# A change to a kernel

A Trainium2 kernel in Tile. Each change is traced through the code before it is run; then its result is given, and at the end why.

## The inputs

From the reference program:

~~~python
D_MODEL = 1024
BATCH = 1
SEQ = 512
DEPTH = 1
HEAD_DIM = 64
NSA_HEADS = 8
NSA_KV_HEADS = 2
SWA_HEADS = 8
SWA_KV_HEADS = 2
N_HEADS = NSA_HEADS + SWA_HEADS
MIX_WIDTH = N_HEADS * HEAD_DIM
CMP_LEN = 32
CMP_STRIDE = 16
CMP_HIDDEN = 128
SEL_LEN = 64
N_SEL = 16
NSA_WINDOW = 512
NSA_Q_BLOCK = 64
SWA_WINDOW = 128
SWA_Q_BLOCK = 128
D_FF = 2816
CONV_W = 3
PLE_DIM = 256
RMS_EPS = 1e-6
NEG_INF = -1e30
FORCE_BONUS = 1e6
NSA_Q_W = NSA_HEADS * HEAD_DIM
NSA_KV_W = NSA_KV_HEADS * HEAD_DIM
NSA_GATE_W = 3 * NSA_HEADS
SWA_Q_W = SWA_HEADS * HEAD_DIM
SWA_KV_W = SWA_KV_HEADS * HEAD_DIM
IN_SPLITS = [NSA_Q_W] + [NSA_KV_W] * 6 + [NSA_GATE_W, SWA_Q_W, SWA_KV_W, SWA_KV_W]
IN_WIDTH = sum(IN_SPLITS)
IN_SPLIT_POINTS = [int(v) for v in np.cumsum(IN_SPLITS)[:-1]]
kernel_name = 'hybrid_nsa_swa_sink_convffn_block'
_drawn_inputs = setup_inputs
def setup_inputs(seed: int = 0) -> dict:
    key = jax.random.key(seed)
    ks = jax.random.split(key, 24)
    f32 = jnp.float32
    L = DEPTH
    def nrm(k, shape, scale):
        return jax.random.normal(k, shape, f32) * scale
    def gain(k):
        return 1.0 + 0.02 * jax.random.normal(k, (L, D_MODEL), f32)
    return {
        'x': nrm(ks[0], (BATCH, SEQ, D_MODEL), 1.0),
        'p': nrm(ks[1], (DEPTH, BATCH, SEQ, PLE_DIM), 1.0),
        'attn_pre_g': gain(ks[2]),
        'w_in': nrm(ks[3], (L, D_MODEL, IN_WIDTH), D_MODEL ** -0.5),
        'cmp_pe_k': nrm(ks[4], (L, CMP_LEN, HEAD_DIM), 0.02),
        'cmp_w1_k': nrm(ks[5], (L, CMP_LEN * HEAD_DIM, CMP_HIDDEN), (CMP_LEN * HEAD_DIM) ** -0.5),
        'cmp_w2_k': nrm(ks[6], (L, CMP_HIDDEN, HEAD_DIM), CMP_HIDDEN ** -0.5),
        'cmp_pe_v': nrm(ks[7], (L, CMP_LEN, HEAD_DIM), 0.02),
        'cmp_w1_v': nrm(ks[8], (L, CMP_LEN * HEAD_DIM, CMP_HIDDEN), (CMP_LEN * HEAD_DIM) ** -0.5),
        'cmp_w2_v': nrm(ks[9], (L, CMP_HIDDEN, HEAD_DIM), CMP_HIDDEN ** -0.5),
        'sinks': nrm(ks[10], (L, SWA_HEADS), 1.0),
        'w_o': nrm(ks[11], (L, MIX_WIDTH, D_MODEL), MIX_WIDTH ** -0.5),
        'attn_post_g': gain(ks[12]),
        'mlp_pre_g': gain(ks[13]),
        'w_gate_up': nrm(ks[14], (L, D_MODEL, 2 * D_FF), D_MODEL ** -0.5),
        'conv_w': nrm(ks[15], (L, CONV_W, D_FF), CONV_W ** -0.5),
        'conv_b': nrm(ks[16], (L, D_FF), 0.01),
        'w_down': nrm(ks[17], (L, D_FF, D_MODEL), D_FF ** -0.5),
        'mlp_post_g': gain(ks[18]),
        'w_ple': nrm(ks[19], (L, PLE_DIM, D_MODEL), PLE_DIM ** -0.5),
        'w_ple_gate': nrm(ks[20], (L, D_MODEL, D_MODEL), D_MODEL ** -0.5),
    }
def setup_inputs(seed=0):
    import zlib
    import numpy as np
    out = dict(_drawn_inputs(seed))
    spreads = {}
    factors = {'cmp_pe_k': 8.0,
     'cmp_pe_v': 6.058,
     'attn_post_g': 3.629,
     'mlp_pre_g': 3.42,
     'conv_b': 23.411,
     'mlp_post_g': 18.652}
    for name, (base, spread) in spreads.items():
        noise = np.random.default_rng([zlib.crc32(name.encode()), seed]).standard_normal(out[name].shape)
        drawn = base * np.exp(spread * noise) if base else spread * noise
        out[name] = __import__('jax').numpy.asarray(drawn.astype(out[name].dtype))
    for name, factor in factors.items():
        out[name] = (out[name] * factor).astype(out[name].dtype)
    return out
~~~

## The kernel

This version passes the check below. Parts that the changes do not touch are left out, as marked.

~~~python
from bisect import insort
from contextlib import contextmanager
import numpy as np
import concourse.bass as bass
import concourse.tile as tile
from concourse import mybir
F32 = mybir.dt.float32
F32R = mybir.dt.float32r
I32 = mybir.dt.int32
AF = mybir.ActivationFunctionType
ALU = mybir.AluOpType
P = 128
T = 512
D = 1024
KC = D // P
NFF = 22
NQT = T // P
HD = 64
NCMP = 32
EPS = 1e-6
BIG = 1e34
SLOPES = [float(np.float32(2.0 ** (-(h + 1) / 2.0))) for h in range(16)]
C_GPRE, C_GPOST, C_GMLP, C_GMPOST = 0, 8, 16, 24
C_CW = 32
C_CB = C_CW + 3 * NFF
C_SINK = C_CB + NFF
C_PEK = C_SINK + 8
C_PEV = C_PEK + 16
NCOL = C_PEV + 16
URGENT = -100000
# ... lines 31 to 36 stand in the diff
DIRECT = 3
NB = 4
H = T // 2
HALF = [slice(h * H, (h + 1) * H) for h in range(2)]
TCARGS = dict(schedule_with_timeline_sim=True)
WARM = 9
EARLY = 5
PAIRS = 2
THIRD = (NCMP + 2 * T) // 3
UNITS = 3
SHIFT = {("l", 4): 0.88, ("pe2", 2): -4.0, ("v", 4): 1.95, ("oe", 3): -1.52, ("e", 3): 1.52, ("s", 4): -0.33,
         ("pm", 2): 1.91, ("pn", 2): -0.47, ("g", 4): 1.14, ("oh", 2): 0.97, ("fe", 3): 0.12, ("rc", 3): -1.18,
         ("gc", 2): 1.04, ("m", 4): 0.11, ("n", 4): -2.1}
ORDER = [(k, g, qt) for k in "ns" for g in range(2) for qt in (3, 0, 2, 1)]
PLE_PS = ["mm", "s", "mm", "s", "mm", "s", "o", "s"]
ETAG = ["pt", "u", "u", "u"]
LATE_PS = ["mm", "s", "mm", "s", "s", "mm", "s", "s"]
CYC = ["s", "o", "t", "t", "s", "mm", "s", "mm"]
class Plan:
    LAG = 0.17
    LAGPE = 0.33
    def __init__(self, rooms):
        self.rooms = rooms
        self.ops = {}
        self.users = {}
        self.busy = {p: [] for p in rooms}
    def held(self, room, token):
        self.users[token] = set()
        self.busy[room].append(token)
    def add(self, name, eng, us, rank, f, after=(), take=(), use=(), land=0.0, beside=None):
        assert name not in self.ops, name
        if rank < 100:
            rank += SHIFT.get((name[0], len(name)), 0.0)
        self.ops[name] = (eng, us, rank, f, [a for a in after if a], list(take), land, beside)
        for _, token in take:
            self.users.setdefault(token, set()).add(name)
        for token in use:
            self.users.setdefault(token, set()).add(name)
    def order(self, free):
        ops, done, out, rel = self.ops, {}, [], {}
        todo, uses, then, since, left = {}, {}, {}, {}, {}
        open_ = {t: set(u) for t, u in self.users.items()}
        for t, u in self.users.items():
            for n in u:
                uses.setdefault(n, []).append(t)
        for name, op in ops.items():
            after = set(op[4])
            left[name], since[name] = len(after), 0.0
            for a in after:
                assert a in ops, (name, a)
                then.setdefault(a, []).append(name)
        rank = lambda n: ops[n][2]
        for name in sorted(ops, key=rank):
            if not left[name]:
                todo.setdefault(ops[name][0], []).append(name)
        never = 1e9
        def ready(name):
            t, take = since[name], ops[name][5]
            for room in {r for r, _ in take}:
                k = sum(r == room for r, _ in take)
                ends = sorted(rel.get(x, never) for x in self.busy[room])
# ... lines 98 to 101 left out
        while len(out) < len(ops):
            best = None
            for eng, names in todo.items():
                pick, f = None, free.get(eng, 0.0)
                for name in names:
                    r = ready(name)
                    if r >= never:
                        continue
# ... lines 110 to 116 left out
            assert best, {e: n[:3] for e, n in todo.items()}
            t, name, eng = best
            op = ops[name]
            todo[eng].remove(name)
# ... lines 121 to 124 left out
            out.append((t, name))
            for room, token in op[5]:
                self.busy[room] = [x for x in self.busy[room] if rel.get(x, never) > t] + [token]
            for token in uses.get(name, ()):
                open_[token].discard(name)
                if not open_[token]:
                    rel[token] = max(done[u] + (self.LAGPE if ops[u][0] == "PE" else self.LAG) for u in self.users[token])
            for n in then.get(name, ()):
# ... lines 133 to 135 left out
                if not left[n]:
                    insort(todo.setdefault(e, []), n, key=rank)
        self.done = done
        return out
    def emit(self, **free):
        for _, name in self.order(free):
            self.ops[name][3]()
class Block:
    def __init__(self, tc, io, ctx):
        self.tc = tc
        self.nc = tc.nc
        self.io = io
        en = ctx.enter_context
        self.cp = en(tc.tile_pool(name="const", bufs=1))
        self.up = en(tc.tile_pool(name="u", bufs=1))
        self.wrp = en(tc.tile_pool(name="wr", bufs=2))
        self.rp = en(tc.tile_pool(name="rb", bufs=2))
        self.sp = en(tc.tile_pool(name="s", bufs=4))
        self.tp = en(tc.tile_pool(name="tiny", bufs=2))
        self.dp = en(tc.tile_pool(name="away", bufs=1, space=bass.MemoryType.DRAM))
        self.pp = en(tc.tile_pool(name="ps", bufs=1, space=bass.MemoryType.PSUM))
        self.n = 0
        self.ordered = False
# ... lines 159 to 164 left out
        keep = tc.cur_priority
# ... lines 166 to 169 left out
    def nm(self, s):
        self.n += 1
        return f"{self.phase}_{s}_{self.n}"
    def u(self, shape, dtype=F32, tag="u"):
        return self.up.tile(shape, dtype, tag=tag, name=self.nm("u"), bufs=SLOTS[tag])
    def s(self, shape, dtype=F32, tag="s"):
        return self.sp.tile(shape, dtype, tag=tag, name=self.nm("s"), bufs={"s": 4, "as": 2}[tag])
    def tiny(self, shape, tag, dtype=F32, bufs=2):
        return self.tp.tile(shape, dtype, tag=tag, name=self.nm(tag), bufs=bufs)
    def ps(self, tag):
        bufs = {"mm": 2, "s": 3, "t": 2, "o": 1}[tag]
        return self.pp.tile([P, T], F32, tag=tag, name=self.nm("ps" + tag), bufs=bufs)
    ROT = ["mm", "s", "t", "mm", "s", "t", "s", "o"]
    def weight(self, src, n=1024, hi_by="act", lo="dve", tag="wh", early=False, keep=False):
        nc = self.nc
        raw = self.raw(src, n) if not early else src
        tags = tag if isinstance(tag, tuple) else (tag, tag)
        hi, lw = (self.up.tile([P, n], F32R, tag=t, name=self.nm("wh"), bufs=SLOTS[t]) for t in tags)
        if hi_by == "act":
            h = nc.scalar.activation(hi, raw, AF.Copy)
        else:
            h = nc.vector.tensor_copy(hi, raw)
        eng = nc.vector if lo == "dve" else nc.gpsimd
        l = eng.tensor_sub(lw, raw, hi.bitcast(F32))
        if keep:
            self.tc.keep_in_program_order(h)
            self.tc.keep_in_program_order(l)
        return hi, lw
    def raw(self, src, n=1024, tag="wr"):
        t = (self.wrp.tile([P, n], F32, tag="wr", name=self.nm("wr")) if tag == "wr" else self.u([P, n], F32, tag))
        self.nc.sync.dma_start(t, src)
        return t
    def mm3(self, ps, wt, off, x, start, stop, keep=False):
        mm = self.nc.tensor.matmul
        hi = wt[0][:, off : off + P]
        lo = wt[1][:, off : off + P]
        r = mm(ps, hi, x[:, 0, :], start=start, stop=False)
        if keep or self.ordered:
            self.tc.keep_in_program_order(r)
        mm(ps, lo, x[:, 0, :], start=False, stop=False)
        mm(ps, hi, x[:, 1, :], start=False, stop=stop)
    def gemm_steps(self, ps, wt, xs, start=True, stop=True):
# ... lines 212 to 215 left out
    def gemm(self, *a, **k):
        for _ in self.gemm_steps(*a, **k):
            pass
    def rstd(self, acc, cname, copy=True):
# ... lines 220 to 222 left out
    def rstd_col(self, acc, cname, tag="t"):
        nc = self.nc
        ps = self.ps(tag)
        n = acc.shape[1] // P
        for tb in range(n):
            r = nc.tensor.matmul(ps[:, tb : tb + 1], acc[:, tb * P : (tb + 1) * P], self.ones, start=True, stop=True)
            if tb == 0:
                self.tc.keep_in_program_order(r)
        v = self.tiny([P, n], "rv")
        nc.vector.tensor_scalar(v, ps[:, 0:n], 1.0 / D, EPS, op0=ALU.mult, op1=ALU.add)
        y = self.cp.tile([P, n], F32, name=cname + "c")
        nc.gpsimd.tensor_tensor(y, v, self.mhalf[:, 0:n], op=ALU.pow)
        return y
# ... lines 236 to 247 left out
    def square_acc(self, acc, src, first, last=False, eng=None):
        nc = self.nc
        if first:
            nc.scalar.activation(acc, src, AF.Square)
        else:
            sq = self.s([P, src.shape[1]])
            nc.scalar.activation(sq, src, AF.Square)
            (eng or (nc.vector if last else nc.gpsimd)).tensor_add(acc, acc, sq)
# ... lines 256 to 269 left out
        warm = self.ps("mm")
# ... lines 271 to 307 left out
    def load_x(self):
# ... lines 309 to 312 left out
        acc = self.s([P, T])
        keep = self.tc.keep_in_program_order
        raws = []
        for c in range(KC):
# ... lines 317 to 320 left out
            wr = self.u([P, 408])
            keep(nc.sync.dma_start(wr, self.io["wv"][c]))
            raws.append((xt, wr))
        def squares(c):
            if c == 0:
                keep(nc.scalar.activation(acc, raws[0][0], AF.Square))
            else:
                sq = self.s([P, T])
                keep(nc.scalar.activation(sq, raws[c][0], AF.Square))
                keep(nc.vector.tensor_add(acc, acc, sq))
        for c, (xt, wr) in enumerate(raws):
# ... lines 332 to 349 left out
    def v_natural(self):
# ... lines 351 to 365 left out
        self.gate = self.cp.tile([P, NQT, 24], F32, name="gate")
# ... lines 367 to 380 left out
    def proj(self, wt, f=None):
        nc = self.nc
        ps = self.ps("mm")
# ... lines 384 to 408 left out
    def compress_in(self, w, c_pe):
# ... lines 410 to 412 left out
        wt = self.weight(w)
        ps = self.ps("mm")
# ... lines 415 to 419 left out
        for g in range(2):
            gs = slice(g * 64, g * 64 + 64)
# ... lines 422 to 425 left out
        xs = self.u([P, 2, T], F32R, "pt")
# ... lines 427 to 432 left out
    def compress(self, hi, lo, w1):
# ... lines 434 to 438 left out
        for half in range(2):
            w1t = self.weight(w1[half], early=True)
            for cc in range(4):
                c = half * 4 + cc
                wh, wl = (w[:, cc * 256 : cc * 256 + 256] for w in w1t)
# ... lines 444 to 449 left out
    def compress_hidden(self, rs):
# ... lines 451 to 453 left out
        pt = self.ps("t")
# ... lines 455 to 467 left out
        self.ordered = True
        for _ in self.proj_q(self.proj_weight(f), f):
            pass
        self.ordered = False
# ... lines 472 to 502 left out
    def scale_rows(self, ap, col, gate=1.0):
        self.tc.keep_in_program_order(self.nc.gpsimd.tensor_scalar(ap, ap, col, gate, op0=ALU.mult, op1=ALU.mult))
    def score(self, o, lhs, kh, kl):
        keep = self.tc.keep_in_program_order
        keep(self.nc.tensor.matmul(o, lhs, kh, start=True, stop=False))
        keep(self.nc.tensor.matmul(o, lhs, kl, start=False, stop=True))
    def soft(self, dst, src, bias, slope, first, out):
        self.tc.keep_in_program_order(self.nc.vector.tensor_tensor_reduce(
            dst, src, bias, op0=ALU.add, op1=ALU.min, scale=slope, scalar=first, accum_out=out))
    def exp(self, p, nm, sm):
        self.tc.keep_in_program_order(self.nc.scalar.activation(p, p, AF.Exp, bias=nm, scale=-1.0, accum_out=sm))
    def plan_units(self, plan, qready):
        nc, a = self.nc, plan.add
        keep = self.tc.keep_in_program_order
# ... lines 517 to 519 left out
        units = ORDER
        self.mixt = [None] * 4
        group = [[] for _ in range(4)]
        for i, (kind, g, qt) in enumerate(units):
# ... lines 524 to 544 left out
            def begin(f, phase=phase):
# ... lines 546 to 550 left out
            if kind == "n":
# ... lines 552 to 558 left out
                for r in range(4):
                    x = S + r / 4
                    f = 2 * g + r // 2
                    def scores(r, b, seg, u=u, kh=kh, kl=kl, f=f, qt=qt, first=tile_p, small=small):
# ... lines 563 to 566 left out
                        ps = u["ps", r, b] = self.ps("s")
                        k0, w, m = seg
                        if m == 1:
                            ks = [t.rearrange("p a n -> p (a n)")[:, k0 : k0 + w] for t in (kh, kl)]
                            o = ps[:, :w]
                        else:
                            ks = [t[:, :, k0 : k0 + w] for t in (kh, kl)]
# ... lines 574 to 587 left out
                    for b, pieces in enumerate(where):
                        d0 = 0
                        for e, (sb, c0, w) in enumerate(pieces):
                            last = e == len(pieces) - 1
# ... lines 592 to 633 left out
                blocks = [(b, kb) for b in range(2) for kb in range(qt + 1)] + [(2, 0)]
            else:
# ... lines 636 to 649 left out
                            u["ps", r // 2] = self.ps("s")
# ... lines 651 to 670 left out
                blocks = [(0, b) for b in range(n // P)]
            nb = len(blocks)
            u["left"] = 2 * nb - (kind == "n")
            for j, (b, kb) in enumerate(blocks):
# ... lines 675 to 680 left out
                def turn(j=j, b=b, kb=kb, u=u, per=per, kind=kind):
                    pt = u["pt", j] = self.ps("t")
# ... lines 683 to 685 left out
                    for r in range(4):
                        if kind == "s":
                            src = u["pk", 0][:, r, kb * P : (kb + 1) * P]
                        else:
                            src = u["pk", r // per][:, r % per, b, kb * P : (kb + 1) * P]
                        keep(nc.tensor.transpose(pt[:, r * P : (r + 1) * P], src, self.ident))
                def high(j=j, u=u):
                    t = u["t", j] = self.u([P, 2, T], F32R, "pt")
                    keep(nc.scalar.activation(t[:, 0, :], u["pt", j], AF.Copy))
                def low(j=j, u=u):
                    t = u["t", j]
                    keep(nc.vector.tensor_sub(t[:, 1, :], u["pt", j], t[:, 0, :].bitcast(F32)))
# ... lines 698 to 711 left out
                    keep(nc.vector.tensor_sub(place(r, True, t), u["pt", j][32 * r : 32 * r + 32, :P], place(r, False, t).bitcast(F32)))
# ... lines 713 to 736 left out
            products = [n for n in plan.ops if n[0] == "v" and n[1] == i]
# ... lines 738 to 745 left out
                keep(nc.vector.tensor_add(u["of"][e * 64 : e * 64 + 64], pr[:, :, e, :], ur[:, :, e, :]))
# ... lines 747 to 752 left out
                keep(nc.gpsimd.tensor_sub(d[1], u["of"], d[0].bitcast(F32)))
# ... lines 754 to 766 left out
    def plan_projections(self, plan, order, due, given):
        nc, io, a = self.nc, self.io, plan.add
        keep = self.tc.keep_in_program_order
        ready = {}
        for n, f in enumerate(order):
            z = {"w": given.get(f)}
            rank = 1000 + 10 * n
            def load(f=f, z=z):
                z["raw"] = self.wrp.tile([P, D], F32, tag="wr", name=self.nm("wr"))
                keep(nc.sync.dma_start(z["raw"], io["win"][f]))
            def high(z=z):
                z["w"] = [self.u([P, D], F32R, "wh") for _ in range(2)]
                keep(nc.scalar.activation(z["w"][0], z["raw"], AF.Copy))
            def low(z=z):
                keep(nc.gpsimd.tensor_sub(z["w"][1], z["raw"], z["w"][0].bitcast(F32)))
# ... lines 782 to 784 left out
                    z["ps"] = self.ps("mm")
                self.mm3(z["ps"], z["w"], c * P, self.xg[c], c == 0, c == KC - 1, keep=True)
            def finish(part, f=f, z=z):
                self.phase = "fill"
                if part == 0:
                    z["v"] = self.s([P, T])
                    if f == 8:
                        keep(nc.vector.tensor_mul(z["v"], z["ps"], self.r1b))
                    else:
                        keep(nc.vector.scalar_tensor_tensor(z["v"], z["ps"], self.qscale[:, f : f + 1], self.r1b,
                                                            op0=ALU.mult, op1=ALU.mult))
                elif part == 1:
                    z["t"] = self.u([P, 2, T], F32R, "tt")
                    keep(nc.scalar.activation(z["t"][:, 0, :], z["v"], AF.Copy))
                else:
                    keep(nc.gpsimd.tensor_sub(z["t"][:, 1, :], z["v"], z["t"][:, 0, :].bitcast(F32)))
            def move(m, f=f, z=z):
                t = z["t"]
                if f == 8:
                    g, part, half = m // 4, m // 2 % 2, m % 2
                    d, x = self.ks[part][half * 64 : half * 64 + 64, g, :], t[g * 64 : g * 64 + 64, part, :]
                else:
                    if m == 0:
                        self.q[f] = self.u([P, 2, T], F32R)
                    half, part = ((0, 0), (0, 1), (1, 1), (1, 0))[m]
# ... lines 810 to 820 left out
            for c in range(KC):
                last = c == KC - 1
# ... lines 823 to 834 left out
    def plan_out(self, plan, mixed):
        nc, io, a = self.nc, self.io, plan.add
        keep = self.tc.keep_in_program_order
        self.mo = []
        self.x1 = []
        z = {}
        def load(c, half):
            t = z["raw", c, half] = self.wrp.tile([P, 4 * P], F32, tag="wr", name=self.nm("wr"))
            keep(nc.sync.dma_start(t, io["wo"][c][:, half * 4 * P : half * 4 * P + 4 * P]))
        def high(c, half, tag):
            t = z["w", c, half] = [self.u([P, 4 * P], F32R, tag) for _ in range(2)]
            keep(nc.scalar.activation(t[0], z["raw", c, half], AF.Copy))
        def low(c, half, eng):
            hi, lo = z["w", c, half]
            keep(eng.tensor_sub(lo, z["raw", c, half], hi.bitcast(F32)))
# ... lines 850 to 852 left out
                z["ps", c, first] = self.ps(tag)
# ... lines 854 to 859 left out
        def out(c, first):
            if first == 0 and c % 2 == 0:
                self.mo.append(self.u([P, 2, T]))
            m = self.mo[c // 2][:, c % 2, :]
            if first == 0:
                keep(nc.scalar.activation(m, z["ps", c, 0], AF.Copy))
            else:
                keep(nc.vector.tensor_add(m, m, z["ps", c, first]))
# ... lines 868 to 872 left out
            keep((nc.vector if c > 5 else nc.gpsimd).tensor_add(z["sq", 0], z["sq", 0], z["sq", c]))
        for c in range(KC):
            for half in range(2):
# ... lines 876 to 879 left out
                wt = [("owt", c, half, i) for i in range(2)]
# ... lines 881 to 885 left out
                for ks in groups:
                    first, last = ks[0], ks[-1]
# ... lines 888 to 905 left out
    def plan_norm(self, plan, z):
        nc, io, a = self.nc, self.io, plan.add
        keep = self.tc.keep_in_program_order
        mm = nc.tensor.matmul
        phase = "r2"
        at = slice
# ... lines 912 to 916 left out
        def load(key, src, room):
            t = self.wrp.tile([P, D], F32, tag="wr", name=self.nm("wr")) if room == "wr" else self.u([P, D], F32, room)
            z["raw", key] = t
            if len(src.shape) == 3:
                t = t.rearrange("p (a t) -> p a t", a=2)
            keep(nc.sync.dma_start(t, src))
        def high(key, tags):
            z["w", key] = [self.u([P, D], F32R, t) for t in tags]
            keep(nc.scalar.activation(z["w", key][0], z["raw", key], AF.Copy))
        def low(key, eng):
            keep(eng.tensor_sub(z["w", key][1], z["raw", key], z["w", key][0].bitcast(F32)))
# ... lines 928 to 932 left out
        for n, (key, src, room, tags, rank) in enumerate(parts):
            early = room == "u"
# ... lines 935 to 939 left out
        def back(j):
            self.x1.append(self.u([P, 2, T], F32, "p"))
            keep(nc.sync.dma_start(self.x1[j], io["xT"][:, 2 * j : 2 * j + 2, :]))
# ... lines 943 to 946 left out
        def ple(i):
            ps = z["ple", i] = self.ps(PLE_PS[i])
            wh, wl = z["w", f"ple{i // 4}"]
# ... lines 950 to 1004 left out
        def last():
            self.acc3 = self.s([P, T])
            keep(nc.vector.tensor_add(self.acc3, self.mo[0][:, 0, :], self.mo[0][:, 1, :]))
        def products(c, part):
            if c == 0 and part == 0:
                self.pss = [self.ps(t) for t in ("s", "mm", "s", "mm")]
            x = self.h2[c][:, part, :]
            for i, ps in enumerate(self.pss):
                for k in range(2 - part):
                    keep(mm(ps, z["w", f"up{i}"][k][:, c * P : c * P + P], x, start=c + part + k == 0, stop=c == KC - 1 and part == 1))
# ... lines 1015 to 1035 left out
    def attention(self):
        io = self.io
# ... lines 1038 to 1044 left out
        self.kn = [[self.u([P, 2, NCMP + T], F32R, "kn") for i in range(2)] for g in range(2)]
# ... lines 1046 to 1058 left out
        self.ks = [self.u([P, 2, T], F32R) for _ in range(2)]
        plan = Plan({"p": 6, "P": 3, "ps": 3, "pt": 2, "po": 1, "mm": 2, "wr": 2, "wh": 6, "tt": 2, "s": 4, "as": 2, "un": UNITS, "u": 26, "kn": 4, "pair": PAIRS})
# ... lines 1061 to 1073 left out
        for i, (kind, _, qt) in enumerate(ORDER):
# ... lines 1075 to 1087 left out
        plan.emit(PE=0.0, SP=-8.0, DVE=2.0, ACT=1.0, POOL=-1.0)
    def norm_half(self, h, r, g, mo, x1, hs):
        nc = self.nc
        keep = self.tc.keep_in_program_order
# ... lines 1092 to 1110 left out
    def back(self, d, tag):
        t = self.u(list(d.shape), F32, tag)
        self.nc.sync.dma_start(t, d)
        return t
# ... lines 1115 to 1148 left out
    def token_sums(self):
        nc = self.nc
        Q = KC // 2
# ... lines 1152 to 1154 left out
        for p in range(Q):
# ... lines 1156 to 1165 left out
            tiles = [self.u([P, 2, T], F32R) for _ in range(4)]
# ... lines 1167 to 1173 left out
        self.x1 = [self.away(x) for x in self.x1]
    def up_rest(self, pending):
        nc, io = self.nc, self.io
        self.phase = "strassen"
        keep = self.tc.keep_in_program_order
        mm = nc.tensor.matmul
        vec, act = nc.vector, nc.scalar
        Q, W = KC // 2, D // 2
        sub, add = vec.tensor_sub, vec.tensor_add
        plan = []
        at = lambda t, f: plan.append((t, len(plan), f))
        start, base = {}, 0.0
        js = range(NPLAIN, NFF)
# ... lines 1187 to 1189 left out
        w, st = {}, {}
        def bank():
            self.nps += 1
            return self.ps(CYC[(self.nps - 1) % 8])
        def load(j):
            w[j] = x = {"m": []}
            for i in range(2):
                t = self.u([P, D], F32, "tt") if i else self.wrp.tile([P, D], F32, tag="wr", name=self.nm("wr"))
                keep(nc.sync.dma_start(t, io["gu"][2 * j + i]))
                x["m"].append(t)
        def high(j, k, src, tags):
            hi, lo = (self.u([P, D], F32R, t) for t in tags)
            w[j][k] = (hi, lo, src)
            keep(act.activation(hi, src, AF.Copy))
        def low(j, k):
            hi, lo, src = w[j][k]
            keep(sub(lo, src, hi.bitcast(F32)))
        def sums(j, n):
            m0, m1 = w[j]["m"]
            if n == 0:
                w[j]["s13"] = self.u([P, D], F32, "pt")
                keep(add(w[j]["s13"][:, :W], m1[:, :W], m1[:, W:]))
            s13 = w[j]["s13"]
            if n == 1:
                w[j]["s24"] = self.u([P, D], F32, "tt")
                keep(sub(w[j]["s24"][:, :W], s13[:, :W], m0[:, :W]))
            if n == 2:
                keep(sub(w[j]["s24"][:, W:], m0[:, W:], w[j]["s24"][:, :W]))
            if n == 3:
                keep(sub(s13[:, W:], m0[:, :W], m1[:, :W]))
# ... lines 1220 to 1225 left out
        def product(j, n):
# ... lines 1227 to 1231 left out
            if k < 3:
                hi, lo = (t[:, i * W : i * W + W] for t in w[j][k][:2])
# ... lines 1234 to 1236 left out
            for p in range(Q):
                x = self.ht[p][b]
                o = slice(p * P, p * P + P)
                r = mm(ps, hi[:, o], x[:, 0, :], start=fresh and p == 0, stop=False, skip_group_check=not fresh)
                if p == 0:
                    keep(r)
                mm(ps, lo[:, o], x[:, 0, :], start=False, stop=False, skip_group_check=not fresh)
                mm(ps, hi[:, o], x[:, 1, :], start=False, stop=p == Q - 1, skip_group_check=not fresh)
        def evict(j, n):
            z = st[j]
            a = self.am[j % 2]
            if n == 0:
                z["s"] = self.sp.tile([P, H], F32, tag="s1", name=self.nm("s1"), bufs=2)
                keep(act.activation(z["s"], z["p"][0], AF.Copy))
                z["e"] = self.s([P, 2, H], tag="as")
            if n in (1, 3):
                keep(act.activation(z["e"][:, n // 2, :], z["p"][0], AF.Copy))
            if n == 2:
                keep(add(a[:, 2 : 2 + H], z["s"], z["p"][1]))
            if n == 4:
                keep(add(z["e"][:, 1, :], z["e"][:, 1, :], z["p"][2]))
            if n == 6:
                keep(add(a[:, 2 + H :], z["e"][:, 0, :], z["p"][2]))
        def plain(j, i):
            ps = bank()
            st[j]["p"].append(ps)
            self.ordered = True
            self.gemm(ps, w[j][i][:2], self.hn)
            self.ordered = False
        def conv(j, n):
            a, z = self.am[j % 2], st[j]
# ... lines 1268 to 1271 left out
            elif n < 3:
                keep(vec.scalar_tensor_tensor(z["c"], a[:, 2 - n : T + 2 - n], wk(2 - n), z["c"], op0=ALU.mult,
                                              op1=ALU.add))
            else:
                keep(act.activation(z["c"], z["c"], AF.Gelu_apprx_tanh))
        def finish(j):
            z = st[j]
            y = self.y_room(j)
            if j in SEVEN:
                for i, u in enumerate((z["p"][0], z["e"][:, 1, :])):
                    t = slice(i * H, i * H + H)
                    keep(vec.tensor_mul(y[:, t], z["c"][:, t], u))
            else:
                keep(vec.tensor_mul(y, z["p"][1], z["c"]))
        G = 1.44
        j = NPLAIN - 1
        st[j] = {"p": pending}
        at(-5.2, lambda j=j: keep(vec.tensor_mul(self.am[j % 2][:, 2:], pending[0], self.r3)))
        at(-4.6, lambda j=j: conv(j, 0))
        at(-4.0, lambda j=j: conv(j, 1))
        at(-3.35, lambda j=j: conv(j, 2))
        at(-2.7, lambda j=j: conv(j, 3))
        at(-2.0, lambda j=j: nc.gpsimd.tensor_mul(st[j]["c"], st[j]["c"], self.r3))
        at(0.3, lambda j=j: finish(j))
        for j in js:
            b = start[j] - (10.5 if j == NPLAIN else start[j] - start[j - 1])
            t = start[j]
            at(b - 7.0, lambda j=j: load(j))
            st[j] = {"p": []}
            if j in SEVEN:
                at(b - 1.0, lambda j=j: sums(j, 0))
                at(b - 0.4, lambda j=j: sums(j, 1))
                at(b + 0.2, lambda j=j: sums(j, 2))
                at(b + 0.8, lambda j=j: sums(j, 3))
                at(b + 0.4, lambda j=j: high(j, 0, w[j]["m"][0], ("wh", "wh")))
                at(b + 1.4, lambda j=j: low(j, 0))
                at(b + 1.85, lambda j=j: last_high(j))
                at(b + 2.55, lambda j=j: last_low(j))
                at(b + 2.9, lambda j=j: high(j, 1, w[j]["s24"], ("p", "p")))
                at(b + 3.95, lambda j=j: low(j, 1))
                at(b + 4.7, lambda j=j: high(j, 2, w[j]["s13"], ("p", "pt")))
                at(b + 6.75, lambda j=j: low(j, 2))
                late = G if j - 1 in SEVEN else 0.0
                end = 7 if j + 1 in SEVEN else 6
                for n in range(7):
                    s = t + G * (0, 1, 2, 3, 4, 5, 0)[n] + (late if n in (1, 2, 3, 4, 5) else 0.0)
                    if n == 6:
                        s = start.get(j + 1, base) + (G if j + 1 in SEVEN else -0.01)
                    at(s, lambda j=j, n=n: product(j, n))
                    at(s + G + (-0.02 if n == 0 and late == 0.0 else 0.2), lambda j=j, n=n: evict(j, n))
                at(s + G + 0.95, lambda j=j: conv(j, 0))
                at(s + G + 2.2, lambda j=j: conv(j, 1))
                at(s + G + 2.85, lambda j=j: conv(j, 2))
                at(s + G + 3.5, lambda j=j: conv(j, 3))
                at(s + G + 5.0, lambda j=j: finish(j))
            else:
                for i in range(2):
                    at(b + 2.0 + 3 * i, lambda j=j, i=i: high(j, i, w[j]["m"][i], ("wh", "wh") if i else ("p", "p")))
                    at(b + 3.0 + 3 * i, lambda j=j, i=i: low(j, i))
                    at(t + 5.44 * i, lambda j=j, i=i: plain(j, i))
                at(t + 5.64, lambda j=j: keep(act.activation(self.am[j % 2][:, 2:], st[j]["p"][0], AF.Copy)))
                at(t + 6.2, lambda j=j: conv(j, 0))
                at(t + 6.8, lambda j=j: conv(j, 1))
                at(t + 7.45, lambda j=j: conv(j, 2))
                at(t + 8.1, lambda j=j: conv(j, 3))
                at(t + 11.1, lambda j=j: finish(j))
        for t, _, f in sorted(plan, key=lambda x: x[:2]):
            f()
    def mlp_up(self):
        self.phase = "mlpup"
        nc, io = self.nc, self.io
        am = self.u([P, 2, T + 2], F32, "kn")
# ... lines 1344 to 1347 left out
        ROT = self.ROT
        pss = self.pss
        raws = []
        for i in range(2):
            raws.append(self.u([P, D], F32, "p"))
            self.load_late(raws[i], io["gu"][NB + 2 + i])
        ahead = [self.weight(io["gu"][NB + i], keep=True) for i in range(2)]
        ahead += [self.weight(r, early=True) for r in raws]
        y3 = self.rstd_col(self.acc3, "r3")
        tiles = [(j, i) for j in range(NB // 2, NPLAIN) for i in range(2)]
        self.yf = []
        pp = {}
        sums = self.token_sums()
        for n, (j, i) in enumerate(tiles):
            wt = ahead.pop(0) if ahead else self.weight(io["gu"][2 * j + i])
            ps = self.ps(CYC[n % 8])
            self.ordered = n < 4
            self.gemm(ps, wt, self.h2)
            self.ordered = False
            pp[j, i] = ps
            if n == 0:
                self.r3 = self.rstd_row(y3, "r3")
                for k in range(NB // 2):
                    self.mlp_tile(k, pss[2 * k], pss[2 * k + 1])
            if i == 1 and j < NPLAIN - 1:
                self.mlp_tile(j, pp[j, 0], pp[j, 1])
            if i == 1 and j >= NPLAIN - 5:
                next(sums, None)
        self.nps = len(tiles)
        self.up_rest([pp[j, i] for i in range(2)])
        self.phase = "mlpup"
        for j in range(DIRECT, NFF):
            self.split_y(j, self.yf[(j - DIRECT) // 2][:, (j - DIRECT) % 2, :])
    def mlp_down(self):
# ... lines 1382 to 1436 stand in the diff
        run(first, 2)
        self.gate_half(0, range(3, 5))
        r = self.rstd_row(y, "r4b", copy=False, tag="o")
        run(first, 2)
        second = self.norm_half(1, r, C_GMPOST, yo, self.x1, self.x2)
        run(second, KC + 1)
        self.gate_half(0, range(5, KC))
        self.gate_half(1, range(KC))
    def gate_half(self, h, cs):
        for k in cs:
            for i in range(NB):
                self.mm3(self.pss[i][:, HALF[h]], self.pgw[i], k * P, self.x2[k][:, :, HALF[h]], k == 0, k == KC - 1,
                         keep=True)
    def ple_gate(self):
        self.phase = "plegate"
        nc, io = self.nc, self.io
        ahead = {c: self.weight(io["wpg"][c], keep=True) for c in (NB, NB + 1)}
        for c in range(KC):
            if c < NB:
                ps = self.pss[c]
            else:
                wt = ahead.get(c) or self.weight(io["wpg"][c])
                ps = self.ps(self.ROT[(c + 1) % 8])
                self.gemm(ps, wt, self.x2)
            s = self.s([P, T])
            nc.scalar.activation(s, ps, AF.Sigmoid)
            nc.vector.tensor_mul(s, s, self.e[c // 2][:, c % 2, :])
            o = self.s([P, T])
            nc.vector.tensor_add(o, s, self.x1[c // 2][:, c % 2, :])
# ... lines 1466 to 1469 left out
        self.tc.cur_priority = LATE
        self.mlp_up()
        self.mlp_down()
        self.ple_gate()
def build(tc, io):
    from contextlib import ExitStack
    with ExitStack() as ctx:
        Block(tc, io, ctx).run()
def tiles(w):
    k, f = w.shape
    return np.ascontiguousarray(w.reshape(k // P, P, f // P, P).transpose(2, 1, 0, 3).reshape(f // P, P, k))
def layout(a):
    x = a["x"][0]
    w = a["w_in"][0]
    chunked = lambda m: np.ascontiguousarray(m.T.reshape(-1, P, T).transpose(1, 0, 2))
    colmat = lambda v: v.reshape(-1, P).T
    pe = lambda p: p.reshape(2, KC, P).transpose(2, 1, 0).reshape(P, 16)
    cols = np.concatenate([
        colmat(a["attn_pre_g"][0]), colmat(a["attn_post_g"][0]), colmat(a["mlp_pre_g"][0]), colmat(a["mlp_post_g"][0]),
        a["conv_w"][0].reshape(3, NFF, P).transpose(2, 1, 0).reshape(P, 3 * NFF), colmat(a["conv_b"][0]),
        np.broadcast_to(a["sinks"][0], (P, 8)), pe(a["cmp_pe_k"][0]), pe(a["cmp_pe_v"][0]),
    ], axis=1)
    win = tiles(np.concatenate([w[:, 0:512], w[:, 1304:1816], w[:, 1816:1944], w[:, 768:896], w[:, 1024:1152],
                                w[:, 512:640], w[:, 640:768]], axis=1))
    wv = np.concatenate([w[:, 896:1024], w[:, 1152:1280], w[:, 1944:2072], w[:, 1280:1304]], axis=1)
# ... lines 1495 to 1507 stand in the diff
    import concourse.bacc as _bacc
    from concourse.bass_utils import run_bass_kernel_spmd as _run
    data = layout({k: np.asarray(v) for k, v in inputs.items()})
    nc = _bacc.Bacc("TRN2", target_bir_lowering=False, num_devices=1, dynamic_dma_scratch_size=1024)
    arrays, io = {}, {}
    for name, a in data.items():
        arrays[f"in_{name}_dram"] = a
        io[name] = nc.dram_tensor(f"in_{name}_dram", a.shape, mybir.dt.from_np(a.dtype), kind="ExternalInput").ap()
    io["out"] = nc.dram_tensor("out_0_dram", (D, T), F32, kind="ExternalOutput").ap()
    with tile.TileContext(nc, **TCARGS) as tc:
        build(tc, io)
    r = _run(nc, [arrays], core_ids=[0])
    return np.ascontiguousarray(r.results[0]["out_0_dram"].T)[None]
~~~

## The check

Each version is built for the chip and then run in the instruction-level simulator with its race detector on. The run must end, and the outputs must be finite and agree with the reference within bounds. A version can fail by a data race, a semaphore race, a deadlock, NaN or inf, wrong values, a read of memory that it has not written, or a refusal by the build. The simulator fills memory that was never written with NaN and refuses most reads of bytes that still belong to an earlier tile. Tile gives a tile its slot at its first write; tiles of one tag take their slots in the order in which the code first writes them, while other ready work may be reordered; a deadlock over slots is found when the kernel is built. The race detector takes semaphore waits and drains, with what follows from them, as order. Queue order serves between TensorE's matmuls and transposes, except in the row-tile case below; on another engine it does not order a compute instruction's write after an earlier compute instruction's read, whatever the distance. It also counts as data races, when nothing orders them, two engines on one PSUM bank and 32-partition quadrant, reads included; two matmuls from different row tiles of one tiling mode into one bank and quadrant; and two Pool instructions in which different Q7 cores both read or both write the same 16 partitions, the cores being counted from each operand's start partition. A wait on an engine's compute instruction covers its earlier compute instructions. Most reads of SBUF or PSUM bytes last written under another tensor's name are refused, padding included.

## Change 1, to the kernel above

~~~diff
--- before.py
+++ after.py
@@ -31,6 +31,8 @@
 FILL = 100000
 LATE = 200000
 SLOTS = {"u": 26, "kn": 4, "p": 6, "pt": 3, "tt": 2, "wh": 6}
+TTAG = ["p"] * 4 + ["kn", "tt", "pt"] + ["u"] * 5
+PLAIN = [0, 1, 2, *range(15, NFF)]
 YTAG = ["kn"] * 3 + ["tt"] + ["p"] * 2 + ["pt"] * 2 + ["u"] * 14
 NPLAIN = 8
 SEVEN = range(9, NFF)
@@ -1382,55 +1384,221 @@
         self.phase = "mlpdown"
         nc, io = self.nc, self.io
         acc = self.s([P, T])
-        yo = [self.u([P, 2, T]) for _ in range(4)]
+        yo = [self.u([P, 2, T])]
         ks = [range(0, 8), range(8, 16), range(16, NFF)]
         self.pgw = []
-        for c in range(KC):
-            m = yo[c // 2][:, c % 2, :]
-            wts = []
-            if c < KC - 1:
-                ps = self.ps(self.ROT[c % 8])
-                for k in ks:
-                    wt = self.weight(io["down"][c][:, k.start * P : k.stop * P], len(k) * P)
-                    self.gemm(ps, wt, [self.y[j] for j in k], k.start == 0, k.stop == NFF)
-                if c == 3:
-                    self.x1 = [self.back(x, "p") for x in self.x1]
-                    self.e = [self.back(x, t) for x, t in zip(self.e, ("pt", "u", "u", "u"))]
-                if 2 <= c < 5:
-                    self.pgw.append(self.weight(io["wpg"][c - 2], tag=("u", "u", ("kn", "tt"))[c - 2]))
-                nc.vector.tensor_copy(m, ps)
-                self.square_acc(acc, m, c == 0)
-        c = KC - 1
+        for c in range(2):
+            m = yo[0][:, c, :]
+            ps = self.ps("tt"[c])
+            for k in ks:
+                wt = self.weight(io["down"][c][:, k.start * P : k.stop * P], len(k) * P)
+                self.gemm(ps, wt, [self.y[j] for j in k], k.start == 0, k.stop == NFF)
+            nc.vector.tensor_copy(m, ps)
+            self.square_acc(acc, m, c == 0)
+        self.down_pairs(acc, yo)
+    def down_pairs(self, acc, yo):
+        nc, io = self.nc, self.io
         keep = self.tc.keep_in_program_order
-        wts = [self.weight(io["down"][c][:, k.start * P : k.stop * P], len(k) * P) for k in ks]
-        raw = self.raw(io["wpg"][3])
-        def last(h, js, ps):
+        mm = nc.tensor.matmul
+        vec, act = nc.vector, nc.scalar
+        sub, add = vec.tensor_sub, vec.tensor_add
+        W = 2 * P
+        G, X = 14 * 0.36, 15 * 0.227
+        plan = []
+        at = lambda t, f: plan.append((t, len(plan), f))
+        plain = [self.y[j] for j in PLAIN]
+        yt, w, st = {}, {}, [{} for _ in range(3)]
+        halves = lambda x: x.rearrange("p (a t) -> p a t", a=2)
+        def token(t, n):
+            if n == 0:
+                b = self.yf[t].rearrange("p a (b t) -> p (a b) t", b=2)
+                x = self.u([P, 4, H], F32)
+                keep(sub(x[:, 0:2, :], b[:, 1:4:2, :], b[:, 0:2, :]))
+                keep(sub(x[:, 2, :], b[:, 3, :], x[:, 0, :]))
+                keep(sub(x[:, 3, :], b[:, 2, :], x[:, 2, :]))
+                yt[t] = [x]
+                return
+            i = n - 1
+            d = self.u([P, 2, T], F32R, TTAG[2 * t + i])
+            v = yt[t][0][:, 2 * i : 2 * i + 2, :].rearrange("p a t -> p (a t)")
+            keep(act.activation(d[:, 0, :], v, AF.Copy))
+            keep(sub(d[:, 1, :], v, d[:, 0, :].bitcast(F32)))
+            yt[t].append(d)
+            if i == 1:
+                tiles = [self.y[DIRECT + 2 * t + i] for i in range(2)] + yt[t][1:]
+                yt[t] = [x[:, :, i * H : i * H + H] for x in tiles for i in range(2)]
+        def load(u, src, n=D):
+            w[u] = {"raw": self.wrp.tile([P, n], F32, tag="wr", name=self.nm("wr"))}
+            keep(nc.sync.dma_start(w[u]["raw"], src))
+        def high(u, key="raw", n=D, tags=("wh", "wh")):
+            z = w[u]
+            z[key, 0], z[key, 1] = (self.u([P, n], F32R, t) for t in tags)
+            keep(act.activation(z[key, 0], z[key][:, :n], AF.Copy))
+        def low(u, key="raw", n=D):
+            z = w[u]
+            keep(sub(z[key, 1], z[key][:, :n], z[key, 0].bitcast(F32)))
+        def sums(u, n):
+            z = w[u]
+            a = [z["raw"][:, i * W : i * W + W] for i in range(4)]
+            if n == 0:
+                z["sum"] = self.u([P, D], F32)
+            q = [z["sum"][:, i * W : i * W + W] for i in range(4)]
+            if n == 0:
+                keep(add(q[0], a[3], a[2]))
+            if n == 1:
+                keep(sub(q[1], q[0], a[0]))
+            if n == 2:
+                keep(sub(q[2], a[0], a[3]))
+            if n == 3:
+                keep(sub(q[3], a[1], q[1]))
+        def products(c, g, part):
+            z = w[c, g]
+            if g == 0 and part == 0:
+                st[c]["z"] = [self.ps(t) for t in (["t", "t", "mm", "mm"] if c == 2 else "ssso")]
+            key = ("raw", "sum")[part]
+            todo = (((0, 0, 2, 0), (1, 2, 0, 0), (2, 7, 1, 0)), ((1, 6, 2, 1), (2, 5, 3, 0), (0, 4, 1, 1), (3, 3, 0, 1)))[part]
+            for i, b, bank, half in todo:
+                o = st[c]["z"][bank][:, HALF[half]]
+                for k in range(2):
+                    x = yt[2 * g + k][b]
+                    m = slice(i * W + k * P, i * W + k * P + P)
+                    keep(mm(o, z[key, 0][:, m], x[:, 0, :], start=g + k == 0, stop=False, skip_group_check=True))
+                    mm(o, z[key, 1][:, m], x[:, 0, :], start=False, stop=False, skip_group_check=True)
+                    mm(o, z[key, 0][:, m], x[:, 1, :], start=False, stop=g == 2 and k == 1, skip_group_check=True)
+        def rest(c, i, k):
+            z = st[c]
+            if k == 0:
+                z["x", i] = self.ps("mm")
+            self.ordered = True
+            wt = w[c, "x", i, k]
+            for n in range(5):
+                self.mm3(z["x", i], (wt["raw", 0], wt["raw", 1]), n * P, plain[5 * k + n], k + n == 0, k + n == 5)
+            self.ordered = False
+        def blocks(c, n):
+            z = st[c]["z"]
+            if n == 0:
+                while len(yo) <= c + 1:
+                    yo.append(self.u([P, 2, T]))
+                st[c]["q"] = self.s([P, T])
+                st[c]["s"] = self.sp.tile([P, H], F32, tag="s1", name=self.nm("s1"), bufs=2)
+                keep(act.activation(st[c]["s"], z[2][:, :H], AF.Copy))
+                keep(act.activation(st[c]["q"][:, :H], z[2][:, :H], AF.Copy))
+            m, q, s = yo[c + 1], st[c]["q"], st[c]["s"]
+            if n == 1:
+                keep(add(s, s, z[2][:, H:]))
+                keep(add(q[:, H:], s, z[1][:, H:]))
+            if n == 2:
+                keep(add(s, s, z[3][:, :H]))
+                keep(add(m[:, 0, :], q, z[0]))
+            if n == 3:
+                keep(add(halves(m[:, 1, :]), s[:, None, :].broadcast_to([P, 2, H]), halves(z[1])))
+        def finish(c, i):
+            m = yo[c + 1][:, i, :]
+            keep(add(m, m, st[c]["x", i]))
+            sq = self.s([P, T])
+            keep(act.activation(sq, m, AF.Square))
+            keep(nc.gpsimd.tensor_add(acc, acc, sq))
+        units, t = [], 0.0
+        xs = lambda c: [(c, "x", i, k) for i in range(2) for k in range(2)]
+        gs = lambda c: [(c, g, part) for g in range(3) for part in range(2)]
+        for u in xs(0) + gs(0) + xs(1) + gs(1) + gs(2) + xs(2):
+            units.append((u, t))
+            t += X if u[1] == "x" else G * (3 / 7, 4 / 7)[u[2]]
+        when = dict(units)
+        begin = [t for _, t in units]
+        for n, (u, t) in enumerate(units):
+            b = begin[n - 2] if n > 1 else -8.0 + 3.0 * n
+            early = min(b - 5.5, t - 9.0)
+            if u[1] == "x":
+                at(early, lambda u=u: load(u, io["dnx"][u[0]][u[2]][u[3]], 5 * P))
+                at(b + 0.3, lambda u=u: high(u, "raw", 5 * P))
+                at(b + 0.9, lambda u=u: low(u, "raw", 5 * P))
+                if u[0] < 2:
+                    at(t, lambda u=u: rest(u[0], u[2], u[3]))
+                    if u[3] == 1:
+                        c, i = u[0], u[2]
+                        at(max(t + X + 0.2, when[c, 2, 1] + G * 4 / 7 + 2.0 + i), lambda c=c, i=i: finish(c, i))
+                continue
+            c, g, part = u
+            v = (c, g)
+            if part == 0:
+                at(early, lambda v=v: load(v, io["dn2"][v[0]][v[1]]))
+                at(b + 0.3, lambda v=v: high(v, "raw", 3 * W))
+                at(b + 1.0, lambda v=v: low(v, "raw", 3 * W))
+                for i in range(4):
+                    at(b + 1.2 + 0.01 * i, lambda v=v, i=i: sums(v, i))
+            else:
+                at(b + 0.3, lambda v=v: high(v, "sum"))
+                at(b + 1.25, lambda v=v: low(v, "sum"))
+            at(t, lambda u=u: products(*u))
+            if g == 2 and part == 1:
+                for i in range(4):
+                    at(t + G * 4 / 7 + 0.2 + 0.4 * i, lambda c=c, i=i: blocks(c, i))
+        for t in range(6):
+            for n in range(3):
+                at(-10.0 + 3.0 * t + 0.8 * n, lambda t=t, n=n: token(t, n))
+        def fetch(n):
+            if n < 4:
+                self.x1[n] = self.back(self.x1[n], "p")
+            else:
+                self.e[n - 4] = self.back(self.e[n - 4], ("pt", "u", "u", "u")[n - 4])
+        z = when[2, 0, 0]
+        for n in range(8):
+            at(z + G + 0.5 + 1.5 * n, lambda n=n: fetch(n))
+        def gate(n, k):
+            u = ("g", n)
+            if k == 0:
+                load(u, io["wpg"][n])
+            if k == 1:
+                high(u, tags=(("u", "u"), ("u", "u"), ("kn", "tt"), ("wh", "wh"))[n])
+            if k == 2:
+                low(u)
+                self.pgw.append((w[u]["raw", 0], w[u]["raw", 1]))
+        x = when[2, "x", 0, 0]
+        for n in range(3):
+            at(x + 0.5 + 3 * n, lambda n=n: gate(n, 0))
+            at(x + 6.0 + 2.5 * n, lambda n=n: gate(n, 1))
+            at(x + 7.0 + 2.5 * n, lambda n=n: gate(n, 2))
+        for t, _, f in sorted(plan, key=lambda x: x[:2]):
+            f()
+        c = 2
+        load(("g", 3), io["wpg"][3])
+        def last(h, i, ps, js=range(10)):
             for j in js:
-                self.mm3(ps, wts[j // 8], j % 8 * P, self.y[j][:, :, HALF[h]], j == 0, j == NFF - 1, keep=True)
-        def out(h, ps):
-            m = yo[c // 2][:, c % 2, HALF[h]]
+                wt = w[2, "x", i, j // 5]
+                self.mm3(ps, (wt["raw", 0], wt["raw", 1]), j % 5 * P, plain[j][:, :, HALF[h]], j == 0, j == 9, keep=True)
+        def out(h, i, ps):
+            m = yo[c + 1][:, i, HALF[h]]
+            keep(add(m, m, ps))
             sq = self.s([P, H])
-            keep(nc.scalar.activation(sq, ps, AF.Square))
-            keep(nc.vector.tensor_copy(m, ps))
+            keep(act.activation(sq, m, AF.Square))
             a = acc[:, HALF[h]]
-            keep(nc.vector.tensor_add(a, a, sq))
-            return a
-        ps0, ps1 = (self.ps(t)[:, HALF[h]] for h, t in enumerate(("s", "mm")))
-        last(0, range(NFF), ps0)
-        a0 = out(0, ps0)
-        last(1, range(5), ps1)
-        y = self.rstd_col(a0, "r4a")
-        last(1, range(5, 10), ps1)
+            return lambda: keep(add(a, a, sq))
+        p00, p01, p10, p11 = (self.ps(t)[:, HALF[h]] for t, h in (("s", 0), ("s", 0), ("s", 1), ("o", 1)))
+        last(0, 0, p00)
+        f0 = out(0, 0, p00)
+        last(0, 1, p01)
+        f1 = out(0, 1, p01)
+        f0()
+        f1()
+        last(1, 0, p10, range(5))
+        y = self.rstd_col(acc[:, HALF[0]], "r4a")
+        last(1, 0, p10, range(5, 10))
+        f0 = out(1, 0, p10)
         r = self.rstd_row(y, "r4a", copy=False)
-        self.pgw.append(self.weight(raw, early=True, keep=True))
-        last(1, range(10, NFF), ps1)
+        gate(3, 1)
+        gate(3, 2)
+        last(1, 1, p11)
         self.phase = "norm"
         self.x2 = []
         run = lambda gen, n: [next(gen, None) for _ in range(n)]
         first = self.norm_half(0, r, C_GMPOST, yo, self.x1, self.x2)
         run(first, 4)
-        a1 = out(1, ps1)
-        self.pss = [self.ps(t) for t in ("s", "s", "s", "mm")]
+        f1 = out(1, 1, p11)
+        f0()
+        f1()
+        a1 = acc[:, HALF[1]]
+        self.pss = [self.ps(t) for t in ("s", "s", "mm", "mm")]
         run(first, 1)
         self.gate_half(0, range(0, 3))
         y = self.rstd_col(a1, "r4b")
@@ -1495,13 +1663,20 @@
     wv = wv.reshape(KC, P, 408)
     w1 = lambda m: m.reshape(2, 2, 4, P, P).transpose(1, 3, 2, 0, 4).reshape(2, P, 1024)
     gu = tiles(a["w_gate_up"][0])
+    down = tiles(a["w_down"][0]).reshape(KC, P, NFF, P)
+    pairs = down[2:].reshape(3, 2, P, NFF, P)
+    cut = pairs[:, :, :, DIRECT : DIRECT + 12].reshape(3, 2, P, 3, 2, 2, P)
+    dn2 = np.stack([cut[:, 0, :, :, :, 0], cut[:, 0, :, :, :, 1], cut[:, 1, :, :, :, 1], cut[:, 1, :, :, :, 0]], axis=3)
+    dn2 = dn2.transpose(0, 2, 1, 3, 4, 5).reshape(3, 3, P, 8 * P)
+    dnx = pairs[:, :, :, PLAIN].reshape(3, 2, P, 2, 5 * P).transpose(0, 1, 3, 2, 4)
     gu = np.stack([gu[:NFF], gu[NFF:]], axis=1).reshape(2 * NFF, P, D)
     wple = tiles(a["w_ple"][0]).reshape(2, 4, P, 256).transpose(0, 2, 1, 3).reshape(2, P, 1024)
     k2, v2 = a["cmp_w2_k"][0], a["cmp_w2_v"][0]
     r = {
         "xT": chunked(x), "pT": chunked(a["p"][0, 0]), "cols": cols, "win": win, "wv": wv,
         "w1k": w1(a["cmp_w1_k"][0]), "w1v": w1(a["cmp_w1_v"][0]), "w2": np.concatenate([k2, k2, v2], axis=1),
-        "wo": tiles(a["w_o"][0]), "gu": gu, "down": tiles(a["w_down"][0]), "wple": wple, "wpg": tiles(a["w_ple_gate"][0]),
+        "wo": tiles(a["w_o"][0]), "gu": gu, "down": down[:2].reshape(2, P, NFF * P), "dn2": dn2, "dnx": dnx,
+        "wple": wple, "wpg": tiles(a["w_ple_gate"][0]),
     }
     return {k: np.ascontiguousarray(v) for k, v in r.items()}
 def kernel(**inputs):
~~~

### Trace

1. Hunks in order.
   - Constants: `TTAG` gives the twelve token-combination tiles their tags (four "p", one each of "kn", "tt" and "pt", five "u"). `PLAIN` lists the ten feature tiles outside 3..14. `SLOTS` is unchanged, with `"wh": 6`.
   - `mlp_down`: only output tiles 0 and 1 keep the direct GEMM, in two "t" banks.
   - `down_pairs` (new): output pairs c = 0..2, each with seven half-width products over three groups g. They accumulate in four banks `z` ("ssso", or "t","t","mm","mm" for c = 2). Plain remainders `rest` use "mm" banks and "wh" weights.
   - Tail: pair 2's remainder is computed by `last(h, i, ps, js)` from `w[2, "x", i, j // 5]`, followed by norm and gate.
   - Host layout: `down` is cut to two tiles; `dn2` [3,3,P,1024] and `dnx` [3,2,2,P,640] are new.

2. Host shapes. `down[2:]` has six tiles and reshapes to (3,2,P,22,P). `DIRECT : DIRECT + 12` is 3..14, reshaped to (3,2,2) blocks: three groups, two blocks, two tiles. After the stack the axes are c, P, g, 4, 2, P, and `transpose(0, 2, 1, 3, 4, 5)` puts g before P, so the result is (3,3,P,1024). `PLAIN` has 3 + 7 = 10 entries, so `dnx` rows are 640 wide, which matches `load(u, ..., 5 * P)`. These shapes agree.

3. Token sums. Does `token` read each `yf` tile's right blocks? `yf[t]` covers tiles 3+2t and 4+2t; its rearranged axis is tile-by-half, four blocks of 256. `x[:, 0:2]` takes second half minus first half for both tiles; blocks 2 and 3 are filled from what is already written. All four are written before `act.activation(d[:, 0, :], v, ...)`. `yt[t]` ends with eight views: four from `y`, four from `yt`. The indices 0, 2, 4, 5, 6, 7, 3 used by `products` all exist.

4. Vector operands. `add(q[:, H:], s, z[1][:, H:])` and `add(halves(m[:, 1, :]), s..., halves(z[1]))` each have one PSUM input, as does `add(m, m, ps)`. The Trainium skill allows at most one PSUM tensor input on VectorE. `nc.gpsimd.tensor_add(acc, acc, sq)` touches SBUF only. These operands are legal.

5. Tags other than "wh". "p": two `YTAG` slots plus four from `TTAG` make six, and the `x1` fetches begin at `z + G + 0.5`, after both parts of group 0 of c = 2, which are the last readers of the four. "kn" is 3 + 1 = 4, "tt" is 1 + 1 = 2, "pt" is 2 + 1 = 3. "u": fourteen from `YTAG`, five from `TTAG`, four `yo`, so 23 of 26; token's scratch `x`, the sums, three of the `e` fetches and gates 0 and 1 take "u" tiles too. The tags of the `yf` tiles are not printed. For the tail, `gate` 2 uses ("kn","tt") after the group-1 tiles have been read. No cycle shows here.

6. PSUM bits: can the two halves of one bank share `start=g + k == 0`? Take bank 2.
   - Group 0, part 0, entry (0,0,2,0): half 0, k = 0, start=True, then five more matmuls accumulate.
   - Group 0, part 1, entry (1,6,2,1): half 1 of the same bank, k = 0, start=True.
   - By the Trainium skill's PSUM page, a first matmul clears the written-bits over the whole 2 KiB bank in the quadrants it writes; M is 128, so that is all four.
   - Group 1, part 0, half 0: start=False with bits clear, so its first matmul overwrites the group-0 sum.

   Banks 0 and 1 follow the same course, half 1 being started in part 1. `skip_group_check=True` does not remove the clearing. So group 0's first-half products in three banks are lost for every pair. The values stay finite and wrong, provided the run is reached.

7. "wh" slots: how many tiles are alive at the tail? `high(u, key="raw", n=D, tags=("wh", "wh"))` takes two per call. In the unit loop, `at(b + 0.3, lambda u=u: high(u, "raw", 5 * P))` has no condition on c; `rest` is under `if u[0] < 2`. So `xs(2)` = (2,x,0,0), (2,x,0,1), (2,x,1,0), (2,x,1,1) makes 4 × 2 = 8 tiles, none of which is read anywhere in the plan.

8. Run the last units against six slots. Earlier product weights are released by `products` on TensorE. (2,x,0,0) then holds slots 1 and 2, (2,x,0,1) holds 3 and 4, (2,x,1,0) holds 5 and 6. `high` for (2,x,1,1) needs two more. A 640-wide tile still takes a whole slot of its tag, so no packing makes room. `gate` 0, 1 and 2 use other tags and free none.

9. Who frees a slot? The readers are the `last` calls, issued after the plan:
   - `last(0, 0, p00)` reads (2,x,0,0) and (2,x,0,1), but does not finish with them.
   - `last(0, 1, p01)` reads (2,x,1,0) for j = 0..4 and (2,x,1,1) for j = 5..9.
   - `last(1, 0, p10, range(5))` is the final reader of (2,x,0,0).
   - `last(1, 0, p10, range(5, 10))` is the final reader of (2,x,0,1).
   - `last(1, 1, p11)` is the final reader of (2,x,1,0).

   So the earliest release is after `last(1, 0, p10, range(5))`. It passes `keep=True` to `mm3`, which pins the first matmul of each step with `keep_in_program_order(r)`. That puts it behind `last(0, 1, p01)` on TensorE.

10. Close the circle. `last(0, 1, p01)` at j = 5 waits for the hi tile of (2,x,1,1). That tile's ACT copy waits for a "wh" slot. The slot waits for `last(1, 0, p10, range(5))`, which is held behind j = 5. ACT is blocked too: the copy is `keep`ed ahead of the Square in `out(0, 0, p00)`. Could another order escape? Only by moving the h = 1 matmuls ahead of the pinned h = 0 ones, which the pins exclude. The replaced tail held three weight pairs, exactly six tiles, so `SLOTS` fitted it; four pairs do not fit.

11. Remaining tail places. PSUM "s" has three banks: p00, p01 and p10 take them, and p11 takes "o"; all are distinct, so these groups do not clear each other. `gate(3, 1)` takes two further "wh" tiles after the release of step 9 and adds no new cycle. `yo[c + 1]` exists through the `while` loop.

12. Weighing. There are two faults. The lost partial sums of step 6 appear only when the kernel runs and outputs are compared. The slot cycle of steps 7 to 10 holds on every schedule the pins permit, and is met when the kernel is built, so it comes first. The forecast is a deadlock over the "wh" slots; if the pins were looser than their name, wrong values would follow instead.

Verdict before the run: it deadlocks (chance of passing: 3 in 100).

### Result

The version deadlocked.

~~~text
DeadlockException: Deadlock detected!
Tile mlpdown_wr_1217_6647 (needed by I-6648, InstDMACopy from kernel.py::1432) is waiting for a slot of tag 'wr' of pool 'wr' (bufs=2); all of that tag's slots are held by mlpdown_wr_1207_6622, mlpdown_wr_1215_6637.
Tile mlpdown_u_1218_6649 (needed by I-6651, InstActivation from kernel.py::1436) is waiting for a slot of tag 'wh' of pool 'u' (bufs=6); all of that tag's slots are held by mlpdown_u_1202_6589, mlpdown_u_1203_6590, mlpdown_u_1205_6619, mlpdown_u_1206_6620, mlpdown_u_1213_6634, mlpdown_u_1214_6635.
If the tiles on a line above must be live at the same time, raise bufs= for their tag or give some of them another tag.
  line 1692, in kernel: with tile.TileContext(nc, **TCARGS) as tc:
~~~

## Trying a fix

Steps 7 to 10 found this fault. Tag 'wh' (bufs=6) is full: u_1202/1203, u_1205/1206 and u_1213/1214 are the first three pair-2 remainder weights, and u_1218 belongs to the fourth. Tiles wr_1207 and wr_1215 wait behind that pinned copy. Step 6's clearing of the written-bits is mended too.

~~~diff
--- before.py
+++ after.py
@@ -1463,5 +1463,5 @@
                     x = yt[2 * g + k][b]
                     m = slice(i * W + k * P, i * W + k * P + P)
-                    keep(mm(o, z[key, 0][:, m], x[:, 0, :], start=g + k == 0, stop=False, skip_group_check=True))
+                    keep(mm(o, z[key, 0][:, m], x[:, 0, :], start=g + k + half == 0, stop=False, skip_group_check=True))
                     mm(o, z[key, 1][:, m], x[:, 0, :], start=False, stop=False, skip_group_check=True)
                     mm(o, z[key, 0][:, m], x[:, 1, :], start=False, stop=g == 2 and k == 1, skip_group_check=True)
@@ -1512,5 +1512,6 @@
             if u[1] == "x":
                 at(early, lambda u=u: load(u, io["dnx"][u[0]][u[2]][u[3]], 5 * P))
-                at(b + 0.3, lambda u=u: high(u, "raw", 5 * P))
+                tags = ("p", "p") if u == (2, "x", 1, 1) else ("wh", "wh")
+                at(b + 0.3, lambda u=u, tags=tags: high(u, "raw", 5 * P, tags))
                 at(b + 0.9, lambda u=u: low(u, "raw", 5 * P))
                 if u[0] < 2:
~~~

Tag "p" has six slots. The four x1 fetches take four, and after group 0 of pair 2 the other two are likely free for the fourth weight, so "wh" peaks at six and gate 3 reuses released slots. With one start per bank, half 1 overwrites on its clear bits and keeps half 0. Left-out norm_half is the risk: it may need "p" slots or more "s" tiles than the deferred squares leave. Chance of passing: 76 in 100.

The patched version passed the check.

In the message wr_1207 and wr_1215 hold the two "wr" slots, and the tile that waits for one is wr_1217. By the times in the plan, wr_1207 is the source of the blocked copy, and wr_1215 is that of gate 0, whose copy comes after it. The run confirms both hunks together; neither was tested alone, and the patched version was not run on a chip. The patch cures the slot cycle, and the change is kept whole. It gives up the two spare "p" slots at the tail. Raising "wh" in `SLOTS` would be another place, if SBUF has room. That those "p" slots were free, and what `norm_half` needs, were guesses at left-out lines; the pass bears them out.

## Why change 1 failed

A slot is released only after the last reader of its tile. Here the first release of a "wh" slot lies behind a pinned matmul that itself needs the waiting tile. The slot count in the code and the pinned order decide. Before the change, the tail held three weight pairs in six slots.

Second fault, by the Trainium skill's PSUM page: a first matmul clears the written-bits of its whole bank in the quadrants it writes, so two sums that are open at once in two halves of one bank and in the same quadrants may have at most one start between them, on the first matmul issued there. No run showed the wrong sums by themselves.

On a chip. The build stops while the instructions are being ordered, so no program exists and nothing reaches a chip.

The trace in hindsight. The forecast was right. Steps 7 to 10 decided it.

Step 3 is false: "second half minus first half for both tiles". `b[:, 1:4:2, :]` is blocks 1 and 3 and `b[:, 0:2, :]` is blocks 0 and 1, so `x[:, 1]` is tile 1's second half minus tile 0's second half.

Step 7 is false: "none of which is read anywhere in the plan". `low` reads each hi tile there; only the matmul readers come later.

The first result settles that the pins left no escaping order. Step 6's clearing is supported by the PSUM page; the patched version passes with the changed `start`, but the old flag was never run past the build. The tags of `yf`, left out, stay open.

To carry over. When weights are prepared inside a plan but their final matmuls are moved after it, count the tiles of that tag alive at the plan's end against its slots, and check whether the first release is pinned behind a matmul that needs the next tile.
